# A change to a kernel

A Trainium2 kernel in raw Bass. Each change is traced through the code before it is run; then its result is given, and at the end why.

## The inputs

From the reference program:

~~~python
D_MODEL = 2048
BATCH = 1
SEQ = 128
DEPTH = 1
DEC_BATCH = 1
DEC_SEQ = 256
PAST_LEN = 128
GRID_W = 64
D_MIX = D_MODEL
GLA_WIDTH = D_MIX // 2
GLA_HEADS = 4
GLA_DV = GLA_WIDTH // GLA_HEADS
GLA_DK = GLA_DV // 2
GLA_KDIM = GLA_HEADS * GLA_DK
GLA_RANK = 16
GLA_TAU = 16.0
GLA_CHUNK = 64
HY_WIDTH = D_MIX - GLA_WIDTH
HY_ORDER = 2
HY_SHORT = 3
HY_BANDS = 16
HY_PE_DIM = 1 + 2 * HY_BANDS
HY_FILTER_HIDDEN = 64
HY_TARGET = 1e-2
HY_FAST_PCT = 0.3
HY_SLOW_PCT = 1.5
N_GROUPS = 4
EXP_PER_GROUP = 4
N_EXPERTS = N_GROUPS * EXP_PER_GROUP
TOP_K_IN_GROUP = 2
D_EXPERT = D_MODEL // 4
N_IN_COLS = 2 * GLA_KDIM + 2 * GLA_WIDTH + 2 * GLA_RANK + (HY_ORDER + 1) * HY_WIDTH
EPS = 1e-6
kernel_name = 'hybrid_gla_hyena_hmoe_diffusion_step'
~~~

The reference program's inputs, by name, type and shape:

~~~text
x_prompt: float32 [1, 128, 2048]
x_sample: float32 [1, 256, 2048]
c: float32 [1, 2048]
state_gla_fwd: float32 [1, 1, 4, 128, 256]
state_gla_bwd: float32 [1, 1, 4, 128, 256]
c_ctx: float32 [2048]
w_ada: float32 [1, 2048, 12288]
b_ada: float32 [1, 12288]
g_pre_mix: float32 [1, 2048]
g_post_mix: float32 [1, 2048]
g_pre_ffn: float32 [1, 2048]
g_post_ffn: float32 [1, 2048]
w_in: float32 [1, 2048, 6176]
w_dec_f: float32 [1, 16, 512]
b_dec_f: float32 [1, 512]
w_dec_b: float32 [1, 16, 512]
b_dec_b: float32 [1, 512]
g_gla: float32 [1, 256]
hy_conv_w: float32 [1, 3, 3072]
hy_conv_b: float32 [1, 3072]
hy_w1: float32 [1, 33, 64]
hy_b1: float32 [1, 64]
hy_w2: float32 [1, 64, 64]
hy_b2: float32 [1, 64]
hy_w3: float32 [1, 64, 4096]
hy_freq: float32 [1, 64]
hy_bias: float32 [1, 2, 1024]
g_hy: float32 [1, 1024]
w_out: float32 [1, 2048, 2048]
w_router_grp: float32 [1, 2048, 4]
b_router_grp: float32 [1, 4]
w_router_exp: float32 [1, 2048, 16]
b_router_exp: float32 [1, 16]
w_exp_gate: float32 [1, 16, 2048, 512]
w_exp_up: float32 [1, 16, 2048, 512]
w_exp_down: float32 [1, 16, 512, 2048]
~~~

## The kernel

This version passes the check below. Parts that the changes do not touch are left out, as marked.

~~~python
import math
from contextlib import ExitStack
import numpy as np
import concourse.bass as bass
from concourse import mybir
F32 = mybir.dt.float32
I32 = mybir.dt.int32
ALU = mybir.AluOpType
ACT = mybir.ActivationFunctionType
AX = mybir.AxisListType
P = 128
D = 2048
KT = D // P
SEQ, DEC = 128, 256
NT = (SEQ + DEC) // P
TOK = NT * P
# ... lines 17 to 21 left out
HYW = 1024
HALF = HYW // 2
BANDS, HID = 16, 64
PE_DIM = 1 + 2 * BANDS
# ... lines 26 to 29 left out
NCOL = 512
COL_Q, COL_K, COL_V, COL_G = 0, 512, 1024, 2048
COL_LR, COL_HY = 3072, 3104
SLOT = 4096
RING = 3
BLK = 64
# ... lines 36 to 42 left out
TILES = [[0], [1, 2]]
# ... lines 44 to 49 stand in the diff
    sel = np.zeros((P, 2, P), np.float32)
# ... lines 51 to 63 left out
    same = (i[:, None] // CHUNK) == (i[None, :] // CHUNK)
# ... lines 65 to 67 left out
    even, odd = np.outer(i, w), np.outer(i + 0.5, w)
    ahead = [np.cos(even), np.sin(even), np.cos(odd), np.sin(odd)]
    back = [m.T / n for m, n in zip(ahead[:2] + ahead, (P, P, 2 * P, 2 * P, 2 * P, 2 * P))]
    dft = np.stack(ahead + back, 1)
    pe, decay = np.zeros((PE_DIM, TOK), np.float32), np.zeros((P, NT, HYW), np.float32)
    bands = np.linspace(1e-4, BANDS - 1, BANDS, dtype=np.float32).astype(np.float64)
    rate = np.abs(np.linspace(math.log(1e-2) / 1.5, math.log(1e-2) / 0.3, HYW, dtype=np.float32))
    for tiles in TILES:
# ... lines 76 to 87 left out
    def op(self, ins, sem=None):
        sem = self.step if sem is None else sem
        ins.then_inc(sem, 1)
        self.n[sem.name] = self.n.get(sem.name, 0) + 1
        self.last = (sem, self.n[sem.name])
    def sync(self):
        self.e.wait_ge(*self.last)
ARENA = 26624
MIX = 6144
AT_ARENA = RING * SLOT
AT_HT = AT_ARENA + ARENA
AT_MOD = AT_HT + KT * TOK
# ... lines 100 to 103 left out
def build(nc, T):
    ctx = ExitStack()
    with ctx:
        def sb(name, shape, dt=F32):
            return ctx.enter_context(nc.sbuf_tensor("s_" + name, shape, dt))
        sems = {}
        def S(name):
            if name not in sems:
                sems[name] = ctx.enter_context(nc.semaphore(name))
            return sems[name]
# ... lines 114 to 116 left out
        hT = mem[:, AT_HT:AT_MOD].rearrange("p (k t) -> p k t", k=KT)
# ... lines 118 to 121 left out
        ones = sb("ones", [P, P])
# ... lines 123 to 126 left out
        colB = sb("colB", [P, 96])
        hdn = sb("hdn", [P, TOK])
        stat = sb("stat", [P, 64])
# ... lines 130 to 135 left out
        ident, tri = base[:, 0:P], base[:, P:2 * P]
        sel = base[:, 2 * P:4 * P].rearrange("p (c m) -> p c m", c=2)
# ... lines 138 to 144 left out
        ps = ctx.enter_context(nc.psum_tensor("ps", [P, 8, NCOL], F32))
        def region(start, *shape, rows=P):
            n = int(np.prod(shape))
            assert start + n <= ARENA, (start, n)
            v = arena[0:rows, start:start + n]
            if len(shape) == 1:
                return v
            names = "abcde"[:len(shape)]
            sizes = dict(zip(names, shape))
            return v.rearrange(f"p ({' '.join(names)}) -> p {' '.join(names)}", **sizes)
        x_sb = region(2 * MIX, NT, D)
        y_sb = region(3 * MIX, NT, D)
        h_tm = region(0, NT, D)
        w1s = region(24576, HID, rows=PE_DIM)
        w2s = region(24640, 2 * HID, rows=HID)
        pe_sb = region(24768, TOK, rows=PE_DIM)
        ftmp = region(23552, 2, TOK)
        rowsA = region(25856, P, rows=50)
        rowsB = region(25984, P, rows=96)
        reset = region(26112, TOK)
        one_col = region(26496, 2, 32)
        wlr = region(21504, KT, 2 * RANK)
# ... lines 167 to 172 stand in the diff
        Pb = [region(MIX + 3072 * d, HEADS, TOK) for d in range(2)]
        Bb = [region(MIX + 1536 + 3072 * d, HEADS, TOK) for d in range(2)]
        ksT = [region(2 * MIX + 1536 * d, NT, HEADS * DK) for d in range(2)]
        vtm = region(2 * MIX + 3072, NT, HEADS * DV)
        gtm = region(3 * MIX, NT, HEADS * DV)
# ... lines 178 to 194 stand in the diff
            return v.rearrange(f"p ({' '.join(names)}) -> p {' '.join(names)}", **dict(zip(names, shape)))
        wr = at(AT_GAIN, KT, 32)
# ... lines 197 to 233 left out
        h_dram = nc.dram_tensor("h_rows", [TOK, D], F32).ap()
# ... lines 235 to 240 stand in the diff
        def nth_read(reader, key):
            names = used[uses[key][0]]
            return sum(reader in uses[k][1] for k in names[:uses[key][2]])
        def wait_read(eng, reader, key):
            eng.wait_ge(S(f"free_{reader}{uses[key][0]}"), nth_read(reader, key))
        def take(pe, bank, key, readers=("dve",)):
            assert key not in uses, key
            if used[bank]:
                for r in uses[used[bank][-1]][1]:
                    wait_read(pe, r, used[bank][-1])
            uses[key] = (bank, readers, len(used[bank]) + 1)
            used[bank].append(key)
        def filled(key):
            return S(f"full{uses[key][0]}")
        def read(eng, key):
            bank, _, nth = uses[key]
            eng.wait_ge(S(f"full{bank}"), nth)
            return bank
        def freed(reader, key):
            return S(f"free_{reader}{uses[key][0]}")
# ... lines 261 to 270 left out
        def slot_done(ins, key=None):
# ... lines 272 to 295 left out
        def piece_src(n):
            q, a, b = chunk_place(n // PIECES)
            rows = n % PIECES * 2 * P
            cols = q * D + 2 * a * NCOL
# ... lines 300 to 315 left out
        def _(pe):
            mm, tr = nc.tensor.matmul, nc.tensor.transpose
            pe.wait_ge(S("in_base"), 16)
# ... lines 319 to 330 stand in the diff
                take(pe, bank, key)
                pe.wait_ge(S("chunk_ready"), m + 1)
                for c in range(2):
                    for j in range(2):
                        r = 32 * (2 * a + j)
                        mi = mm(ps[r:r + 32, bank, b * 256:(b + 1) * 256], one_col[:, c, :],
                                chunk_sums(m)[:, c, j * 256:(j + 1) * 256], start=(c == 0), stop=(c == 1),
                                skip_group_check=True)
                mi.then_inc(filled(key), 1)
            ada_at = [0]
            def ada_step():
# ... lines 342 to 344 left out
                for n in range(8):
# ... lines 346 to 351 left out
                    if k == KT - 1 and n == 3:
                        m.then_inc(filled(key), 1)
                slot_done(m, key if k == KT - 1 else None)
# ... lines 355 to 373 stand in the diff
                    m = tr(ps[:, bank, m_ * P:(m_ + 1) * P], mod[:, q, m_ * P:(m_ + 1) * P], ident)
                m.then_inc(filled(f"modT{q}"), 1)
# ... lines 376 to 379 left out
            def project_half(key, kind, w, col0, kh, readers=("act",), between=None, banks=(0, 1, 2, 3),
                             head=iter(()), turn=iter(())):
                n = 4 if kind == "fm" else NT
                v = next_slot(pe, w_block(w, kh * 8 * P, col0))
                for m_ in range(n):
                    bk = f"{key}_{m_}"
                    if kh == 0:
                        take(pe, banks[m_], bk, readers)
                    if m_ == 2 and between:
                        between()
                    for k in range(8):
                        kk = kh * 8 + k
                        if key == "q" and m_ == 0:
                            pe.wait_ge(S("h_modulated"), kk + 1)
                        if kind == "fm":
                            m = mm(ps[:, banks[m_], 0:TOK], v[:, k, m_ * P:(m_ + 1) * P], hT[:, kk, :],
                                   start=(kk == 0), stop=(kk == KT - 1))
                        else:
                            m = mm(ps[:, banks[m_], :], hT[:, kk, m_ * P:(m_ + 1) * P], v[:, k, :],
                                   start=(kk == 0), stop=(kk == KT - 1))
                        if k == 7 and (m_ < n - 1 or kh == 0):
                            if kh == 1:
                                m.then_inc(filled(bk), 1)
                            if m_ == n - 1:
                                slot_done(m)
                        elif k == 7:
                            slot_done(m, bk)
                        if (m_ * 8 + k + 1) % n == 0:
                            next(head, None)
                    next(turn, None)
                if (key, kh) in ADA_SUMS:
                    ada_sum(ADA_SUMS[key, kh])
# ... lines 412 to 459 left out
            def gla_output(h, t):
# ... lines 461 to 470 left out
                for d, c in inter:
                    r = CHUNK * (c % 2)
                    m = mm(ps[r:r + CHUNK, o, 0:DV], Pb[d][:, h, c * CHUNK:(c + 1) * CHUNK],
                           Sst[:, d, STATE_IN[d][c], :], start=False, stop=(d, c) == inter[-1],
                           skip_group_check=True)
                m.then_inc(filled(f"o{h}{t}"), 1)
# ... lines 477 to 485 left out
            def hy_turn(hb, part, banks=(2, 3, 2), chunk=None):
                for t in range(NT):
                    if t == 0:
                        wait_read(pe, "dve", f"hy{hb}{part}_3")
# ... lines 490 to 494 left out
                    m.then_inc(filled(key), 1)
                    if t == NT - 1 and chunk is not None:
                        ada_sum(chunk)
                    yield
# ... lines 499 to 530 stand in the diff
                    wait_read(pe, "act", f"zx{ho // 2}0{NT - 1}")
                for t, table, row, bank in ((0, COS, 0, 3), (0, SIN, 1, 2), (1, COS, 2, 4), (2, COS_ODD, 3, 7),
                                            (1, SIN, 4, 5), (2, SIN_ODD, 5, 6)):
                    transform(zx[:, 0, t, :], table, f"Z{ho}{row}", bank, ("act",) if t == 2 else ("dve",))
            def conv_back(ho):
                for t in range(NT):
                    pe.wait_ge(S("Y_ready"), 6 * ho + 2 * t + 2)
# ... lines 538 to 541 left out
                    m.then_inc(filled(f"c{ho}{t}"), 1)
            project_half("g1", "tm", w_in, COL_G + NCOL, 0)
            project_half("g1", "tm", w_in, COL_G + NCOL, 1, head=gla_head(0))
            for hb, part, ho in HYENA_BLOCKS:
                where = (f"hy{hb}{part}", "fm", w_in, COL_HY + part * HYW + hb * HALF)
                both = ("act", "dve")
# ... lines 548 to 557 left out
                if ho == 0:
                    project_half(*where, 0, both, turn=hy_turn(0, 1, (7, 7, 7), 11))
                else:
# ... lines 561 to 569 stand in the diff
            def turn_y(g, banks):
                pe.wait_ge(*((S("ygla_ready"), NT * HEADS), (S("yhy_ready"), NT))[g])
                for kt in range(8):
# ... lines 573 to 579 left out
                    m.then_inc(filled(f"yT{g}{kt}"), 1)
# ... lines 581 to 681 left out
            pe.sem_inc(S("x_turns"), 1)
# ... lines 683 to 793 left out
        def _(sp):
# ... lines 795 to 843 left out
            for t in range(NT):
                if t == NT - 1:
                    sp.wait_ge(filled("h223"), uses["h223"][2])
                    load_weights(1, 2)
                wait_read(sp, "act", f"h2{t}3")
                sp.dma_start(h_dram[t * P:(t + 1) * P, :], h_tm[:, t, :]).then_inc(S("h_stored"), 16)
# ... lines 850 to 865 left out
            for half in range(2):
                c = slice(half * (D // 2), (half + 1) * (D // 2))
                sp.wait_ge(S("out_ready"), half + 3)
# ... lines 869 to 871 left out
        def _(pool):
            g = Engine(pool, S("pool_step"))
# ... lines 874 to 880 stand in the diff
            for c in range(2):
# ... lines 882 to 890 left out
            for i, name in enumerate(("g_pre_mix", "g_post_mix", "g_pre_ffn", "g_post_ffn")):
# ... lines 892 to 897 stand in the diff
            pool.wait_ge(S("wdec_zero"), 1)
            for j in range(4):
# ... lines 900 to 913 stand in the diff
                else:
                    wait_read(pool, "dve", f"o{h - 1}2")
                for d, name in enumerate(("state_gla_fwd", "state_gla_bwd")):
                    pool.dma_start(Sst[:, d, 2, :], T[name][0, 0, h]).then_inc(S("in_s0"), 16)
                wait_read(pool, "dve", f"upd{h}11")
                for d, name in enumerate(("new_fwd", "new_bwd")):
                    pool.dma_start(T[name][0, 0, h], Sst[:, d, 1, :]).then_inc(S("state_out"), 16)
            for i in range(3):
                rows = slice((NE - 1) * BLK + i * DEC, (NE - 1) * BLK + (i + 1) * DEC)
                pool.dma_start(y_dram[rows, :], T["x_sample"][0]).then_inc(S("y_filled"), 16)
            pool.wait_ge(S("in_base"), 16)
            pool.dma_start(y_dram[Y_ROWS:Y_ROWS + 1, :].rearrange("o (r n) -> (o r) n", r=8), base[2:10, 2 * P:4 * P]
# ... lines 926 to 944 stand in the diff
                               ).then_inc(S("gate_rows"), 16)
            wait_read(pool, "dve", "c32")
            for t in range(NT):
                pool.dma_start(x_sb[:, t, :], x_rows[t]).then_inc(S("in_x_again"), 16)
# ... lines 949 to 961 left out
            pool.dma_start(br[:, 0:NG], T["b_router_grp"].broadcast_to([P, NG])).then_inc(S("in_router"), 16)
            pool.dma_start(br[:, NG:NG + NE], T["b_router_exp"].broadcast_to([P, NE])).then_inc(S("in_router"), 16)
# ... lines 964 to 967 left out
            def fetch(b):
                pool.wait_ge(S("x_turns"), b * 2 + 1)
# ... lines 970 to 1002 left out
        def _(act):
            a = Engine(act, S("act_step"))
# ... lines 1005 to 1018 stand in the diff
            act.wait_ge(S("sT_zero"), 1)
            for c in range(2):
                a.op(A(sT[:, :, c], colA[:, 16 * c:16 * c + 16], ACT.Silu), S("sT_ready"))
            act.wait_ge(S("sin_arg"), 1)
            a.op(A(ftmp[0:HID, 1, :], ftmp[0:HID, 0, :], ACT.Sin), S("hid_ready"))
            def squares(src, junk, col):
                a.sync()
                a.op(A(junk, src, ACT.Square, accum_out=stat[:, col:col + 1]))
            def roots(col, n, width):
# ... lines 1028 to 1049 stand in the diff
            for d in range(2):
                for h in range(HEADS):
# ... lines 1052 to 1113 left out
                conv_middle(0, 1, m_)
# ... lines 1115 to 1136 stand in the diff
                    key = f"yT{g}{kt}"
                    b = read(act, key)
# ... lines 1139 to 1146 left out
            def h_columns2(t, groups=(0, 2)):
                for g in groups:
                    b = read(act, f"h2T{t}{g}")
                    for i in range(4):
                        kt = 4 * g + i
# ... lines 1152 to 1251 left out
            for n, t in enumerate(ORDER):
                for half in range(2):
                    act.wait_ge(S("rows_up"), 2 * n + half + 1)
# ... lines 1255 to 1264 left out
        def _(dve):
# ... lines 1266 to 1268 left out
            def inverse_roots(col, n):
                rms_n[0] += 1
                dve.wait_ge(S("rms"), rms_n[0])
                v.op(ve.reciprocal(stat[:, col:col + n], stat[:, col:col + n]))
                v.sync()
# ... lines 1274 to 1281 stand in the diff
                v.op(ve.tensor_scalar(u, ps[0:n_rows, b, 0:TOK], fcol[0:n_rows, bcol:bcol + 1], fcol[0:n_rows, 2:3],
                                      ALU.add, ALU.mult),
                     freed("dve", key))
                v.sync()
                v.op(ve.tensor_scalar(n, u, 1 / (2 * math.pi), MAGIC, ALU.mult, ALU.add))
                v.sync()
                v.op(ve.tensor_scalar(n, n, MAGIC, None, ALU.subtract))
                v.sync()
                v.op(ve.scalar_tensor_tensor(out=u, in0=n, scalar=-TWO_PI_HI, in1=u, op0=ALU.mult, op1=ALU.add))
                v.sync()
                v.op(ve.scalar_tensor_tensor(out=u, in0=n, scalar=-TWO_PI_LO, in1=u, op0=ALU.mult, op1=ALU.add))
                v.sync()
                v.op(ve.tensor_scalar(u, u, PI_SAFE, -PI_SAFE, ALU.min, ALU.max), S("sin_arg"))
            dve.wait_ge(S("in_mlp"), 16 * 9)
            sine_argument("hid1", 0, HID)
            def mod_chunk(m):
# ... lines 1298 to 1301 left out
                r, cols = slice(64 * a, 64 * a + 64), slice(256 * h, 256 * h + 256)
# ... lines 1303 to 1318 left out
            def ada_steps():
                for m in range(CHUNKS):
# ... lines 1321 to 1324 left out
                    for i in range(PIECES):
                        n = PIECES * m + i
                        dve.wait_ge(S(f"piece{n % 4}"), 32 * (n // 4 + 1))
                        for k in range(2):
# ... lines 1329 to 1338 left out
                            if i == PIECES - 1 and k == 1:
                                v.sync()
                                dve.sem_inc(S("chunk_ready"), 1)
                            yield
            ada = ada_steps()
# ... lines 1344 to 1353 stand in the diff
                b = read(dve, f"modT{q}")
# ... lines 1355 to 1360 left out
            wait_read(dve, "act", f"xT{KT - 1}")
            for kt in range(KT):
                for c, toks in ((0, slice(0, SEQ)), (1, slice(SEQ, TOK))):
                    v.op(ve.tensor_scalar(hT[:, kt, toks], hT[:, kt, toks], modT[:, 1, c, kt:kt + 1],
# ... lines 1365 to 1370 stand in the diff
                    wait_read(dve, "act", f"la{d}{h}")
# ... lines 1372 to 1374 left out
            dve.wait_ge(S("pool_const"), 1)
# ... lines 1376 to 1440 left out
            def meanwhile(h, event):
                if h == 2:
                    run(1)
                    if event % 2 == 1:
                        short_conv(0, 0, event // 2)
                else:
                    run((2, 1, 2, 1, 1, 1, 2, 2)[event])
# ... lines 1448 to 1456 left out
            def short_conv(hb, part, m_):
# ... lines 1458 to 1463 left out
                for tap, w in ((0, colB[:, c:c + 1]), (2, colB[:, 48 + c:49 + c])):
# ... lines 1465 to 1468 left out
                    v.op(ve.scalar_tensor_tensor(out=yw[:, :, to(CHUNK)], in0=uw[:, :, fr(CHUNK)], scalar=w,
                                                 in1=yw[:, :, to(CHUNK)], op0=ALU.mult, op1=ALU.add),
# ... lines 1471 to 1523 stand in the diff
                v.op(ve.tensor_tensor(Yb[:, 0, :], Yb[:, 0, :], temps[0], ALU.subtract), S("Y_ready"))
                v.op(ve.tensor_tensor(Yb[:, 1, :], Yb[:, 1, :], temps[1], ALU.add), S("Y_ready"))
# ... lines 1526 to 1532 left out
                products(Yb[:, 2, :], Yb[:, 3, :], 2, temps[0], temps[2], (temps[1], temps[3]))
# ... lines 1534 to 1540 stand in the diff
                for i, (plus, minus) in enumerate(((temps[0], temps[4]), (temps[2], temps[1]))):
                    v.op(ve.tensor_tensor(Yb[:, 2 + i, :], plus, minus, ALU.add), S("Y_ready"))
                for i, (plus, minus) in enumerate(((temps[0], temps[4]), (temps[2], temps[1]))):
                    v.op(ve.tensor_tensor(Yb[:, 4 + i, :], plus, minus, ALU.subtract), S("Y_ready"))
            def gate_conv(ho):
                if ho == 1:
                    dve.wait_ge(S("state_out"), 32 * HEADS)
                for t in range(NT):
                    b = read(dve, f"c{ho}{t}")
                    dst = zx[:, 0, t, :] if ho % 2 == 0 else z2[:, t, ho // 2, :]
# ... lines 1551 to 1576 left out
            for hb, part, ho in HYENA_BLOCKS[2:]:
                if ho > 0:
                    long_conv(ho - 1)
# ... lines 1580 to 1589 stand in the diff
            inverse_roots(20, NT)
# ... lines 1591 to 1595 left out
            def h_columns2(t, groups=(1, 3)):
                for g in groups:
                    b = read(dve, f"h2T{t}{g}")
                    for i in range(4):
                        kt = 4 * g + i
# ... lines 1601 to 1816 left out
    T = {name: nc.dram_tensor("in_" + name, a.shape, mybir.dt.from_np(a.dtype), kind="ExternalInput").ap()
         for name, a in arrays.items()}
    for name, shape in _OUTS:
        T[name] = nc.dram_tensor("out_" + name, shape, F32, kind="ExternalOutput").ap()
# ... lines 1821 to 1823 left out
~~~

## The check

Each version is built for the chip and then run in the instruction-level simulator with its race detector on. The run must end, and the outputs must be finite and agree with the reference within bounds. A version can fail by a data race, a semaphore race, a deadlock, NaN or inf, wrong values, a read of memory that it has not written, or a refusal by the build. The simulator fills memory that was never written with NaN and refuses most reads of bytes that still belong to an earlier tile.

## Change 1, to the kernel above

~~~diff
--- before.py
+++ after.py
@@ -44,6 +44,8 @@
 NROW = 6
 COS, SIN, COS_ODD, SIN_ODD, BACK = 0, 1, 2, 3, 4
 NTAB = 10
+N_FILT = 4
+SPECTRUM_AT = (1, 3, 5, 0, 4, 2)
 def shape_constants():
     ident = np.eye(P, dtype=np.float32)
     tri = np.triu(np.ones((P, P), np.float32), 1)
@@ -167,6 +169,20 @@
         wdec = region(22016, 2, NCOL)
         lrT = region(23040, TOK)
         fcol = region(23424, 4)
+        decay = region(0, NT, HYW)
+        w3 = region(3072, 2, HYW)
+        ahead = region(5120, 4, P)
+        bias_rows = [region(25152, HALF), region(5632, HALF)]
+        scale_rows = [region(21504, HALF), region(22016, HALF)]
+        norm_part = region(22528, 2, P)
+        pick = region(22784, 4, P)
+        hT_flat = hT.rearrange("p k t -> p (k t)")
+        ff = [hT_flat[:, 0:3072].rearrange("p (t d n) -> p t d n", t=NT, d=2), region(MIX, NT, 2, HALF),
+              region(MIX + 3072, NT, 2, HALF), region(0, NT, 2, HALF)]
+        fs = [hT_flat[:, 3072:4608].rearrange("p (t n) -> p t n", t=NT), region(18432, NT, HALF),
+              region(19968, NT, HALF), region(3072, NT, HALF)]
+        other_abs = hT_flat[:, 4608:6144].rearrange("p (t n) -> p t n", t=NT)
+        x_junk = region(MIX + 3072, D)
         qf = region(0, HEADS, TOK)
         kf = region(1536, HEADS, TOK)
         Tb = [region(3072 + 1536 * d, HEADS, TOK) for d in range(2)]
@@ -178,17 +194,12 @@
         Sst = region(21504, 2, 6, DV)
         zx = region(0, 3, NT, HALF)
         hyT = region(4608, 4, TOK)
-        Gs = region(MIX, NROW, HALF)
-        ff = region(MIX + 3072, NT, 2, HALF)
+        spectrum = region(MIX, NROW, HALF)
+        Gs = [spectrum[:, i, :] for i in SPECTRUM_AT]
         Yb = region(MIX + 3072, NROW, HALF)
-        fs = region(MIX + 6144, NT, HALF)
-        temps = [fs[:, 0, :], fs[:, 1, :], fs[:, 2, :], region(15104, HALF), region(15616, HALF), region(17920, HALF)]
-        odd_rows = [temps[3], ff[:, 1, 1, :]]
+        temps = [region(i, HALF) for i in (12288, 12800, 13312, 15104, 15616, 17920)]
         dft = region(MIX + 7680, NTAB, P)
-        decay = region(16384, NT, HALF)
         z2 = region(21504, NT, 2, HALF)
-        w3 = region(24576, HALF)
-        biasr = region(25600, HALF)
         def at(start, *shape, rows=P):
             v = mem[0:rows, start:start + int(np.prod(shape))]
             names = "abc"[:len(shape)]
@@ -235,6 +246,7 @@
         y_dram = nc.dram_tensor("y_slots", [Y_ROWS + 1, D], F32).ap()
         gate_dram = nc.dram_tensor("gate_rows", [2, D], F32).ap()
         prompt_gate = nc.dram_tensor("prompt_gate", [1, D], F32).ap()
+        spec_dram = nc.dram_tensor("filter_spectra", [N_FILT, P, NROW * HALF], F32).ap()
         x_rows = [T["x_prompt"][0], T["x_sample"][0, 0:P], T["x_sample"][0, P:2 * P]]
         out_rows = [T["y_prompt"][0], T["y_sample"][0, 0:P], T["y_sample"][0, P:2 * P]]
         uses, used = {}, {b: [] for b in range(8)}
@@ -319,12 +331,6 @@
             pe.wait_ge(S("in_rowsA"), 16 * 6)
             take(pe, 5, "colA")
             tr(ps[:, 5, 0:50], rowsA, ident[0:50, 0:50]).then_inc(filled("colA"), 1)
-            pe.wait_ge(S("in_rowsB"), 32)
-            take(pe, 4, "colB")
-            tr(ps[:, 4, 0:96], rowsB, ident[0:96, 0:96]).then_inc(filled("colB"), 1)
-            pe.wait_ge(S("in_mlp"), 16 * 9)
-            take(pe, 3, "hid1")
-            mm(ps[0:HID, 3, 0:TOK], w1s, pe_sb, start=True, stop=True).then_inc(filled("hid1"), 1)
             def ada_sum(m):
                 q, a, b = chunk_place(m)
                 key, bank = chunk_key(m), 7
@@ -355,19 +361,107 @@
             def x_turn(kt):
                 take(pe, kt % 2, f"xT{kt}", ("act",))
                 for t in range(NT):
-                    m = tr(ps[:, kt % 2, t * P:(t + 1) * P], h_tm[:, t, kt * P:(kt + 1) * P], ident)
+                    m = tr(ps[:, kt % 2, t * P:(t + 1) * P], x_sb[:, t, kt * P:(kt + 1) * P], ident)
                 m.then_inc(filled(f"xT{kt}"), 1)
+            def x_turns(kts):
+                for kt in kts:
+                    x_turn(kt)
+            def hidden_layer(n):
+                take(pe, 3, f"hid{n}")
+                if n == 1:
+                    pe.wait_ge(S("in_mlp"), 16 * 9)
+                    m = mm(ps[0:HID, 3, 0:TOK], w1s, pe_sb, start=True, stop=True)
+                else:
+                    pe.wait_ge(S("hid_ready"), 1)
+                    m = mm(ps[:, 3, 0:TOK], w2s, ftmp[0:HID, 1, :], start=True, stop=True)
+                m.then_inc(filled(f"hid{n}"), 1)
+            def filter_taps(ho):
+                hb, o = divmod(ho, 2)
+                if ho == 0:
+                    pe.wait_ge(S("in_w3"), 32)
+                    pe.wait_ge(S("hdn_ready"), 1)
+                for t in range(NT):
+                    for d in range(2):
+                        half, key, bank = slice(HID * d, HID * (d + 1)), f"f{ho}{t}{d}", 2 + (2 * t + d) % 4
+                        take(pe, bank, key)
+                        mm(ps[:, bank, :], hdn[half, t * P:(t + 1) * P], w3[half, o, hb * HALF:(hb + 1) * HALF],
+                           start=True, stop=True).then_inc(filled(key), 1)
+            def filter_norms(ho):
+                if ho == 0:
+                    pe.wait_ge(S("pool_const"), 1)
+                pe.wait_ge(S("absf_ready"), NT * (ho + 1))
+                take(pe, 4, f"norm{ho}")
+                for s, tiles in enumerate(TILES):
+                    for t in tiles:
+                        for j in range(4):
+                            m = mm(ps[32 * j:32 * j + 32, 4, s * P:(s + 1) * P], ones[:, 0:32],
+                                   fs[ho][:, t, j * P:(j + 1) * P], start=(t == tiles[0]), stop=(t == tiles[-1]),
+                                   skip_group_check=True)
+                m.then_inc(filled(f"norm{ho}"), 1)
+            def filter_scales(ho):
+                pe.wait_ge(S("norm_inverted"), ho + 1)
+                if ho == 0:
+                    pe.wait_ge(S("pick_ready"), 1)
+                for s in range(2):
+                    bank = (5, 2)[s]
+                    take(pe, bank, f"R{ho}{s}", ("act",))
+                    for j in range(4):
+                        m = mm(ps[:, bank, j * P:(j + 1) * P], pick[:, j, :], norm_part[:, s, :], start=True, stop=True,
+                               skip_group_check=True)
+                    m.then_inc(filled(f"R{ho}{s}"), 1)
+            def filter_spectrum(ho):
+                if ho == 0:
+                    pe.wait_ge(S("in_ahead"), 16)
+                for t, table, row, bank in ((0, COS, 0, 3), (0, SIN, 1, 4), (1, COS, 2, 5), (2, COS_ODD, 3, 2),
+                                            (1, SIN, 4, 3), (2, SIN_ODD, 5, 4)):
+                    pe.wait_ge(S("fsd_ready"), 2 * NT * ho + 2 * t + 1 + table % 2)
+                    take(pe, bank, f"G{ho}{row}")
+                    mm(ps[:, bank, :], ahead[:, table, :], fs[ho][:, t, :] if table % 2 == 0 else ff[ho][:, t, 0, :],
+                       start=True, stop=True).then_inc(filled(f"G{ho}{row}"), 1)
             pe.wait_ge(S("sT_ready"), 2)
             for k in range(KT):
                 ada_step()
-                if k == KT - 8:
-                    pe.wait_ge(S("hid_ready"), 1)
-                    take(pe, 3, "hid2")
-                    mm(ps[:, 3, 0:TOK], w2s, ftmp[0:HID, 1, :], start=True, stop=True).then_inc(filled("hid2"), 1)
+                if k < 2:
+                    hidden_layer(k + 1)
+                elif k == 2:
+                    filter_taps(0)
+                elif k == 3:
+                    pe.wait_ge(S("in_rowsB"), 32)
+                    take(pe, 5, "colB")
+                    tr(ps[:, 5, 0:96], rowsB, ident[0:96, 0:96]).then_inc(filled("colB"), 1)
+                elif k == 4:
+                    filter_norms(0)
+                elif k == 5:
+                    filter_taps(1)
+                elif k == 6:
+                    filter_scales(0)
+                    filter_spectrum(0)
+                elif k == 7:
+                    filter_norms(1)
+                elif k == 8:
+                    filter_taps(2)
+                elif k == 9:
+                    filter_scales(1)
+                    filter_spectrum(1)
                     pe.wait_ge(S("x_scaled"), NT)
-                if KT - 8 <= k < KT - 1:
-                    for kt in range(3 * (k - KT + 8), min(KT, 3 * (k - KT + 8) + 3)):
-                        x_turn(kt)
+                    x_turns(range(0, 3))
+                elif k == 10:
+                    filter_norms(2)
+                    filter_taps(3)
+                    x_turns(range(3, 6))
+                elif k == 11:
+                    filter_scales(2)
+                    filter_spectrum(2)
+                    x_turns(range(6, 9))
+                elif k == 12:
+                    filter_norms(3)
+                    x_turns(range(9, 12))
+                elif k == 13:
+                    x_turns(range(12, 15))
+                elif k == 14:
+                    x_turns(range(15, KT))
+                    filter_scales(3)
+                    filter_spectrum(3)
             def mod_columns(q, bank):
                 take(pe, bank, f"modT{q}")
                 for m_ in range(4):
@@ -499,32 +593,9 @@
             def transform(src, table, key, bank, readers):
                 take(pe, bank, key, readers)
                 mm(ps[:, bank, :], dft[:, table, :], src, start=True, stop=True).then_inc(filled(key), 1)
-            def filter_taps(ho):
-                pe.wait_ge(S("in_w3"), 32 * (ho + 1))
-                if ho == 0:
-                    pe.wait_ge(S("hdn_ready"), 1)
-                for t in range(NT):
-                    for d in range(2):
-                        half, key = slice(HID * d, HID * (d + 1)), f"f{ho}{t}{d}"
-                        take(pe, (7, 4, 5, 6, 7, 4)[2 * t + d], key)
-                        mm(ps[:, uses[key][0], :], hdn[half, t * P:(t + 1) * P], w3[half, :], start=True,
-                           stop=True).then_inc(filled(key), 1)
-            def filter_norms(ho):
-                pe.wait_ge(S("absf_ready"), NT * (ho + 1))
-                for s, tiles in enumerate(TILES):
-                    take(pe, 5 + s, f"norm{ho}{s}")
-                    for t in tiles:
-                        m = mm(ps[:, 5 + s, :], ones[:, :], fs[:, t, :], start=(t == tiles[0]), stop=(t == tiles[-1]))
-                    m.then_inc(filled(f"norm{ho}{s}"), 1)
-            def filter_spectrum(ho):
+            def conv_ahead(ho):
                 if ho == 0:
                     pe.wait_ge(S("in_dft"), 16)
-                for t, table, row, bank in ((0, COS, 0, 4), (0, SIN, 1, 7), (1, COS, 2, 5), (2, COS_ODD, 3, 6),
-                                            (1, SIN, 4, 0), (2, SIN_ODD, 5, 1)):
-                    pe.wait_ge(S("fsd_ready"), 2 * NT * ho + 2 * t + 1 + table % 2)
-                    transform(fs[:, t, :] if table % 2 == 0 else ff[:, t, 0, :], table, f"G{ho}{row}", bank,
-                              ("act",) if t == 2 else ("dve",))
-            def conv_ahead(ho):
                 if ho % 2:
                     wait_read(pe, "dve", f"c{ho - 1}2")
                 else:
@@ -561,9 +632,7 @@
                     project_half(*where, 0, both)
                 if ho > 0:
                     conv_back(ho - 1)
-                filter_taps(ho)
-                project_half(*where, 1, readers=("act", "dve"), between=lambda: filter_norms(ho))
-                filter_spectrum(ho)
+                project_half(*where, 1, both)
                 for _ in hy_turn(hb, part):
                     pass
                 conv_ahead(ho)
@@ -874,7 +943,6 @@
             g.op(nc.gpsimd.memset(sT[:, :, :], 0.0), S("sT_zero"))
             g.op(nc.gpsimd.memset(mod[:, :, :], 0.0), S("rows_zero"))
             g.op(nc.gpsimd.memset(gain[:, :, :], 0.0), S("rows_zero"))
-            g.op(nc.gpsimd.memset(wdec, 0.0), S("wdec_zero"))
             g.op(nc.gpsimd.memset(ones[:, :], 1.0))
             g.op(nc.gpsimd.memset(one_col[:, :, :], 0.0))
             g.sync()
@@ -892,6 +960,41 @@
                 for c in range(2):
                     pool.dma_start(gain[c:P:32, i, :], T[name].rearrange("a (j n) -> (a j) n", j=4)
                                    ).then_inc(S("in_rows"), 16)
+            def load_bias(ho):
+                hb, o = divmod(ho, 2)
+                pool.dma_start(bias_rows[ho % 2], T["hy_bias"][0, o:o + 1, hb * HALF:(hb + 1) * HALF].broadcast_to([P, HALF])
+                               ).then_inc(S(f"in_bias{ho % 2}"), 16)
+            def taps_combined(ho):
+                pool.wait_ge(filled(f"norm{ho}"), uses[f"norm{ho}"][2])
+                g.op(nc.gpsimd.memset(ff[ho][0:1, 0:2, 1, :], 0.0))
+                g.sync()
+                for t in range(NT):
+                    plus, minus = ff[ho][:, t, 0, :], ff[ho][:, t, 1, :]
+                    g.op(nc.gpsimd.tensor_tensor(fs[ho][:, t, :], plus, minus, ALU.add), S("fsd_ready"))
+                    g.op(nc.gpsimd.tensor_tensor(plus, plus, minus, ALU.subtract), S("fsd_ready"))
+            def spectrum_combined(ho):
+                pool.wait_ge(S("spec_parts"), ho + 1)
+                for even, odd, minus in ((ff[ho][:, 2, 1, :], fs[ho][:, 0, :], ff[ho][:, 2, 0, :]),
+                                         (ff[ho][:, 0, 0, :], fs[ho][:, 2, :], ff[ho][:, 1, 0, :])):
+                    g.op(nc.gpsimd.tensor_tensor(minus, even, odd, ALU.subtract), S("spec_whole"))
+                    g.op(nc.gpsimd.tensor_tensor(even, even, odd, ALU.add), S("spec_whole"))
+            def store_spectrum(ho):
+                pool.wait_ge(S("spec_whole"), 4 * (ho + 1))
+                pool.dma_start(spec_dram[ho], ff[ho].rearrange("p t d n -> p (t d n)")).then_inc(S(f"spec_out{ho}"), 16)
+            load_bias(0)
+            load_bias(1)
+            taps_combined(0)
+            spectrum_combined(0)
+            load_bias(2)
+            store_spectrum(0)
+            taps_combined(1)
+            spectrum_combined(1)
+            load_bias(3)
+            taps_combined(2)
+            spectrum_combined(2)
+            taps_combined(3)
+            spectrum_combined(3)
+            g.op(nc.gpsimd.memset(wdec, 0.0), S("wdec_zero"))
             pool.wait_ge(S("h_modulated"), 1)
             pool.dma_start(wlr, w_in[:, COL_LR:COL_LR + 2 * RANK].rearrange("(k p) n -> p k n", p=P)
                            ).then_inc(S("in_lr"), 16)
@@ -900,14 +1003,9 @@
                 r = 32 * j
                 pool.dma_start(wdec[r:r + RANK, 0, :], T["w_dec_f"][0]).then_inc(S("in_dec"), 16)
                 pool.dma_start(wdec[r + RANK:r + 2 * RANK, 1, :], T["w_dec_b"][0]).then_inc(S("in_dec"), 16)
+            for ho in range(1, N_FILT):
+                store_spectrum(ho)
             pool.dma_start(masks[:, :, :], T["k_masks"]).then_inc(S("in_masks"), 16)
-            w3v = T["hy_w3"][0].rearrange("h (d o c) -> h d o c", d=2, o=2)
-            def load_w3(hb, o):
-                for d in range(2):
-                    pool.dma_start(w3[HID * d:HID * (d + 1), :], w3v[:, d, o, hb * HALF:(hb + 1) * HALF]
-                                   ).then_inc(S("in_w3"), 16)
-            pool.wait_ge(S("hdn_ready"), 1)
-            load_w3(0, 0)
             for h in range(HEADS):
                 if h == 0:
                     pool.wait_ge(S("ks_ready"), 2)
@@ -926,19 +1024,12 @@
                            ).then_inc(S("y_filled"), 16)
             wait_read(pool, "dve", "o32")
             wait_read(pool, "act", "o32")
-            pool.dma_start(decay, T["k_decay"][:, :, 0:HALF]).then_inc(S("in_decay"), 16)
             pool.dma_start(dft, T["k_dft"].rearrange("p (i m) -> p i m", m=P)).then_inc(S("in_dft"), 16)
-            for hb in range(2):
-                for o in range(2):
-                    ho = 2 * hb + o
-                    cols = slice(hb * HALF, (hb + 1) * HALF)
-                    if ho > 0:
-                        pool.wait_ge(S("taps_read"), ho)
-                        load_w3(hb, o)
-                        if ho == 2:
-                            pool.dma_start(decay, T["k_decay"][:, :, cols]).then_inc(S("in_decay"), 16)
-                        pool.wait_ge(S("G_done"), ho)
-                    pool.dma_start(biasr, T["hy_bias"][0, o:o + 1, cols].broadcast_to([P, HALF])).then_inc(S("in_bias"), 16)
+            for ho in range(N_FILT):
+                pool.wait_ge(S(f"spec_out{ho}"), 16)
+                if ho > 0:
+                    pool.wait_ge(S("G_read"), ho)
+                pool.dma_start(spectrum.rearrange("p r n -> p (r n)"), spec_dram[ho]).then_inc(S("in_spectrum"), 16)
             pool.wait_ge(S("mod_ready"), 2)
             for c in range(2):
                 pool.dma_start(gate_dram[c].rearrange("(j n) -> j n", j=4), mod[c:P:32, 2, :]
@@ -1005,14 +1096,19 @@
             A = nc.scalar.activation
             def load(dst, src, sem):
                 act.dma_start(dst, src).then_inc(S(sem), 16)
-            load(rowsB[0:72, :], T["hy_conv_w"][0].rearrange("j (m p) -> (j m) p", p=P), "in_rowsB")
-            load(rowsB[72:96, :], T["hy_conv_b"][0].rearrange("(m p) -> m p", p=P), "in_rowsB")
             b2, freq = T["hy_b2"].rearrange("a h -> h a"), T["hy_freq"].rearrange("a h -> h a")
             for dst, src in ((w1s, T["hy_w1"][0]), (w2s[:, 0:HID], T["hy_w2"][0]), (w2s[:, HID:2 * HID], T["hy_w2"][0]),
                              (pe_sb, T["k_pe"]), (fcol[0:HID, 0:1], T["hy_b1"].rearrange("a h -> h a")),
                              (fcol[0:HID, 1:2], b2), (fcol[HID:P, 1:2], b2), (fcol[0:HID, 2:3], freq),
                              (fcol[HID:P, 2:3], freq)):
                 load(dst, src, "in_mlp")
+            w3v = T["hy_w3"][0].rearrange("h (d n) -> h d n", d=2)
+            for d in range(2):
+                load(w3[HID * d:HID * (d + 1), :, :].rearrange("p o n -> p (o n)"), w3v[:, d, :], "in_w3")
+            load(decay, T["k_decay"], "in_decay")
+            load(ahead.rearrange("p i m -> p (i m)"), T["k_dft"][:, 0:4 * P], "in_ahead")
+            load(rowsB[0:72, :], T["hy_conv_w"][0].rearrange("j (m p) -> (j m) p", p=P), "in_rowsB")
+            load(rowsB[72:96, :], T["hy_conv_b"][0].rearrange("(m p) -> m p", p=P), "in_rowsB")
             for t in range(NT):
                 load(x_sb[:, t, :], x_rows[t], "in_x")
             wait_read(act, "dve", "colA")
@@ -1028,22 +1124,48 @@
                 a.sync()
                 s = stat[:, col:col + n]
                 a.op(A(s, s, ACT.Sqrt, bias=stat[:, 62:63], scale=1.0 / width), S("rms"))
-            act.wait_ge(S("in_x"), 16 * NT)
-            for t in range(NT):
-                squares(x_sb[:, t, :], h_tm[:, t, :], t)
-            act.wait_ge(S("eps_ready"), 1)
-            roots(0, NT, D)
-            act.wait_ge(S("sin_arg"), 2)
-            a.op(A(hdn[:, :], ftmp[:, 0, :], ACT.Sin), S("hdn_ready"))
-            def h_columns(name):
-                for kt in range(KT):
-                    b = read(act, f"{name}{kt}")
-                    a.op(A(hT[:, kt, :], ps[:, b, 0:TOK], ACT.Copy), freed("act", f"{name}{kt}"))
-            h_columns("xT")
             def copy_out(key, dst, func=ACT.Copy):
                 b = read(act, key)
                 n = dst.shape[-1]
                 a.op(A(dst, ps[:, b, 0:n], func), freed("act", key))
+            act.wait_ge(S("sin_arg"), 2)
+            a.op(A(hdn[:, :], ftmp[:, 0, :], ACT.Sin), S("hdn_ready"))
+            def tap_sizes(ho):
+                for t in range(NT):
+                    for d in range(2):
+                        wait_read(act, "dve", f"f{ho}{t}{d}")
+                        if d == 1 and ho > 0:
+                            act.wait_ge(S("absf_ready"), NT * ho)
+                        a.op(A((fs[ho], other_abs)[d][:, t, :], ff[ho][:, t, d, :], ACT.Abs), S("abs_done"))
+            def scales_out(ho):
+                for i in range(2):
+                    copy_out(f"R{ho}{i}", scale_rows[i])
+            def x_columns(kts):
+                for kt in kts:
+                    b = read(act, f"xT{kt}")
+                    if kt == 0:
+                        act.wait_ge(S("spec_out0"), 16)
+                    if kt == 12:
+                        act.wait_ge(S("absf_ready"), NT * N_FILT)
+                    a.op(A(hT[:, kt, :], ps[:, b, 0:TOK], ACT.Copy), freed("act", f"xT{kt}"))
+            tap_sizes(0)
+            act.wait_ge(S("in_x"), 16 * NT)
+            for t in range(NT):
+                squares(x_sb[:, t, :], x_junk, t)
+            act.wait_ge(S("eps_ready"), 1)
+            roots(0, NT, D)
+            tap_sizes(1)
+            scales_out(0)
+            tap_sizes(2)
+            scales_out(1)
+            x_columns(range(0, 3))
+            tap_sizes(3)
+            x_columns(range(3, 6))
+            scales_out(2)
+            x_columns(range(6, KT))
+            scales_out(3)
+            for ho in range(1, N_FILT):
+                act.wait_ge(S(f"spec_out{ho}"), 16)
             for m_ in range(4):
                 copy_out(f"q_{m_}", qf[:, m_, :])
             copy_out("lr", lrT)
@@ -1115,22 +1237,15 @@
             for t in range(NT):
                 rows_out(0, 1, t)
             for hb, part, ho in HYENA_BLOCKS[2:]:
-                if ho is not None:
-                    for t in range(NT):
-                        for d in range(2):
-                            wait_read(act, "dve", f"f{ho}{t}{d}")
-                            a.op(A((fs, Gs)[d][:, t, :], ff[:, t, d, :], ACT.Abs), S("abs_done"))
                 for m_ in range(4):
                     conv_middle(hb, part, m_)
-                for i in range(2):
-                    copy_out(f"G{ho}{3 + 2 * i}", odd_rows[i])
                 if hb == 1:
                     wait_read(act, "dve", f"c{ho - 1}2")
                 for t in range(NT):
                     rows_out(hb, part, t)
                 for i in range(2):
-                    if i == 0:
-                        act.wait_ge(S("G_done"), ho + 1)
+                    if i == 0 and ho > 0:
+                        act.wait_ge(S("Y_ready"), 6 * ho)
                     copy_out(f"Z{ho}{3 + 2 * i}", temps[2 + i])
             def y_columns(g):
                 for kt in range(8):
@@ -1274,8 +1389,7 @@
             v.op(ve.memset(stat[:, 62:63], EPS), S("eps_ready"))
             b = read(dve, "colA")
             v.op(ve.tensor_copy(colA[:, :], ps[:, b, 0:50]), freed("dve", "colA"))
-            b = read(dve, "colB")
-            v.op(ve.tensor_copy(colB[:, :], ps[:, b, 0:96]), freed("dve", "colB"))
+            v.op(ve.tensor_copy(pick, ident[:, 0:P:32].unsqueeze(2).to_broadcast([P, 4, P])), S("pick_ready"))
             def sine_argument(key, bcol, n_rows):
                 b = read(dve, key)
                 u, n = ftmp[0:n_rows, 0, :], ftmp[0:n_rows, 1, :]
@@ -1344,10 +1458,57 @@
             def run(n):
                 for _ in range(n):
                     next(ada)
+            sine_argument("hid2", 1, P)
+            def tap_products(ho):
+                hb = ho // 2
+                if ho == 0:
+                    dve.wait_ge(S("in_decay"), 16)
+                for t in range(NT):
+                    for d in range(2):
+                        key = f"f{ho}{t}{d}"
+                        b = read(dve, key)
+                        v.op(ve.tensor_tensor(ff[ho][:, t, d, :], ps[:, b, :], decay[:, t, hb * HALF:(hb + 1) * HALF],
+                                              ALU.mult), freed("dve", key))
+                for t in range(NT):
+                    dve.wait_ge(S("abs_done"), 2 * (NT * ho + t + 1))
+                    v.op(ve.tensor_tensor(fs[ho][:, t, :], fs[ho][:, t, :], other_abs[:, t, :], ALU.add), S("absf_ready"))
+            def invert_norms(ho):
+                b = read(dve, f"norm{ho}")
+                if ho > 0:
+                    wait_read(dve, "act", f"R{ho - 1}1")
+                v.op(ve.reciprocal(norm_part.rearrange("p s n -> p (s n)"), ps[:, b, 0:2 * P]), freed("dve", f"norm{ho}"))
+                v.sync()
+                dve.sem_inc(S("norm_inverted"), 1)
+            def spectrum_parts(ho):
+                f, q = ff[ho], fs[ho]
+                for row, s_, dst in ((0, 0, f[:, 0, 1, :]), (1, 0, f[:, 1, 1, :]), (2, 1, f[:, 2, 1, :]),
+                                     (3, 1, q[:, 0, :]), (4, 1, f[:, 0, 0, :]), (5, 1, q[:, 2, :])):
+                    b = read(dve, f"G{ho}{row}")
+                    wait_read(dve, "act", f"R{ho}{s_}")
+                    if row < NT:
+                        dve.wait_ge(S("fsd_ready"), 2 * NT * ho + 2 * row + 2)
+                    v.op(ve.tensor_tensor(dst, ps[:, b, :], scale_rows[s_], ALU.mult), freed("dve", f"G{ho}{row}"))
+                v.sync()
+                dve.wait_ge(S(f"in_bias{ho % 2}"), 16 * (ho // 2 + 1))
+                for i, dst in enumerate((f[:, 0, 1, :], f[:, 2, 1, :])):
+                    v.op(ve.tensor_tensor(dst, dst, bias_rows[ho % 2], ALU.add), S("spec_parts") if i == 1 else None)
+            tap_products(0)
+            b = read(dve, "colB")
+            v.op(ve.tensor_copy(colB[:, :], ps[:, b, 0:96]), freed("dve", "colB"))
+            invert_norms(0)
+            tap_products(1)
+            spectrum_parts(0)
             inverse_roots(0, NT)
             for t in range(NT):
-                v.op(ve.tensor_scalar(h_tm[:, t, :], x_sb[:, t, :], stat[:, t:t + 1], None, ALU.mult), S("x_scaled"))
-            sine_argument("hid2", 1, P)
+                v.op(ve.tensor_scalar(x_sb[:, t, :], x_sb[:, t, :], stat[:, t:t + 1], None, ALU.mult), S("x_scaled"))
+            invert_norms(1)
+            tap_products(2)
+            spectrum_parts(1)
+            invert_norms(2)
+            tap_products(3)
+            spectrum_parts(2)
+            invert_norms(3)
+            spectrum_parts(3)
             mod_row(0)
             mod_row(1)
             def mod_columns(q, i):
@@ -1365,6 +1526,8 @@
                                           modT[:, 0, c, kt:kt + 1], ALU.mult, ALU.add),
                          S("h_modulated") if c == 1 else None)
             run(26)
+            for ho in range(1, N_FILT):
+                dve.wait_ge(S(f"spec_out{ho}"), 16)
             for d in range(2):
                 for h in range(HEADS):
                     b = read(dve, f"la{d}{h}")
@@ -1471,53 +1634,14 @@
                          freed("dve", key) if tap == 2 else None)
                     if tap == 0:
                         v.sync()
-            def filter_sums(ho, meanwhile):
-                dve.wait_ge(S("in_decay"), 16 * (ho // 2 + 1))
-                for t in range(NT):
-                    for d in range(2):
-                        key = f"f{ho}{t}{d}"
-                        b = read(dve, key)
-                        v.op(ve.tensor_tensor(ff[:, t, d, :], ps[:, b, :], decay[:, t, :], ALU.mult), freed("dve", key))
-                v.sync()
-                dve.sem_inc(S("taps_read"), 1)
-                for t in range(NT):
-                    dve.wait_ge(S("abs_done"), 2 * (NT * ho + t + 1))
-                    v.op(ve.tensor_tensor(fs[:, t, :], fs[:, t, :], Gs[:, t, :], ALU.add), S("absf_ready"))
-                v.op(ve.memset(ff[0:1, 0:2, 1, :], 0.0))
-                v.sync()
-                meanwhile()
-                dve.wait_ge(filled(f"norm{ho}1"), uses[f"norm{ho}1"][2])
-                for t in range(NT):
-                    v.op(ve.tensor_tensor(fs[:, t, :], ff[:, t, 0, :], ff[:, t, 1, :], ALU.add), S("fsd_ready"))
-                    v.op(ve.tensor_tensor(ff[:, t, 0, :], ff[:, t, 0, :], ff[:, t, 1, :], ALU.subtract), S("fsd_ready"))
-                for s in range(2):
-                    b = read(dve, f"norm{ho}{s}")
-                    v.op(ve.reciprocal(temps[4 + s], ps[:, b, :]), freed("dve", f"norm{ho}{s}"))
-            def filter_spectrum(ho):
-                dve.wait_ge(S("in_bias"), 16 * (ho + 1))
-                for row in range(2):
-                    b = read(dve, f"G{ho}{row}")
-                    v.op(ve.tensor_tensor(Gs[:, row, :], ps[:, b, :], temps[4], ALU.mult), freed("dve", f"G{ho}{row}"))
-                for i in range(2):
-                    e = read(dve, f"G{ho}{2 + 2 * i}")
-                    wait_read(dve, "act", f"G{ho}{3 + 2 * i}")
-                    v.op(ve.tensor_tensor(Gs[:, 2 + i, :], ps[:, e, :], odd_rows[i], ALU.add))
-                    v.op(ve.tensor_tensor(Gs[:, 4 + i, :], ps[:, e, :], odd_rows[i], ALU.subtract),
-                         freed("dve", f"G{ho}{2 + 2 * i}"))
-                    v.sync()
-                    for row in (2 + i, 4 + i):
-                        v.op(ve.tensor_tensor(Gs[:, row, :], Gs[:, row, :], temps[5], ALU.mult))
-                v.sync()
-                for row in (0, 2, 4):
-                    v.op(ve.tensor_tensor(Gs[:, row, :], Gs[:, row, :], biasr, ALU.add), S("G_done") if row == 4 else None)
-                v.sync()
             def products(re, im, g, out_re, out_im, swap, re_read=None, im_read=None):
-                v.op(ve.tensor_tensor(out_re, re, Gs[:, g, :], ALU.mult))
-                v.op(ve.tensor_tensor(swap[0], im, Gs[:, g + 1, :], ALU.mult))
-                v.op(ve.tensor_tensor(out_im, re, Gs[:, g + 1, :], ALU.mult), re_read)
-                v.op(ve.tensor_tensor(swap[1], im, Gs[:, g, :], ALU.mult), im_read)
+                v.op(ve.tensor_tensor(out_re, re, Gs[g], ALU.mult))
+                v.op(ve.tensor_tensor(swap[0], im, Gs[g + 1], ALU.mult))
+                v.op(ve.tensor_tensor(out_im, re, Gs[g + 1], ALU.mult), re_read)
+                v.op(ve.tensor_tensor(swap[1], im, Gs[g], ALU.mult), im_read)
                 v.sync()
             def long_conv(ho):
+                dve.wait_ge(S("in_spectrum"), 16 * (ho + 1))
                 zr, zi = read(dve, f"Z{ho}0"), read(dve, f"Z{ho}1")
                 products(ps[:, zr, :], ps[:, zi, :], 0, Yb[:, 0, :], Yb[:, 1, :], temps[0:2],
                          freed("dve", f"Z{ho}0"), freed("dve", f"Z{ho}1"))
@@ -1534,7 +1658,7 @@
                 v.op(ve.tensor_tensor(temps[0], temps[0], temps[1], ALU.subtract))
                 v.op(ve.tensor_tensor(temps[2], temps[2], temps[3], ALU.add))
                 v.sync()
-                products(Yb[:, 4, :], Yb[:, 5, :], 4, temps[4], temps[1], (temps[5], temps[3]))
+                products(Yb[:, 4, :], Yb[:, 5, :], 4, temps[4], temps[1], (temps[5], temps[3]), None, S("G_read"))
                 v.op(ve.tensor_tensor(temps[4], temps[4], temps[5], ALU.subtract))
                 v.op(ve.tensor_tensor(temps[1], temps[1], temps[3], ALU.add))
                 v.sync()
@@ -1580,10 +1704,9 @@
                     if ho == 2:
                         mod_chunk(12)
                     gate_conv(ho - 1)
-                filter_sums(ho, lambda: run(4))
+                run(4)
                 for m_ in range(4):
                     short_conv(hb, part, m_)
-                filter_spectrum(ho)
             long_conv(3)
             run(8)
             gate_conv(3)
~~~

### Trace

1. The diff in order.
 - Constants: `N_FILT`, `SPECTRUM_AT`.
 - Regions: `decay` 0..3072, `w3` 3072..5120, `ahead` 5120..5632, `bias_rows` at 25152 and 5632, `scale_rows` at 21504 and 22016, `norm_part` 22528, `pick` 22784..23296. `ff[0]`, `fs[0]` and `other_abs` fill hT. `ff[1]` is 6144, `ff[2]` 9216, `ff[3]` 0; `fs[1..3]` are 18432, 19968, 3072; `x_junk` is 9216..11264.
 - `Gs` becomes a list of rows of `spectrum`; `temps` keeps its first addresses; `spec_dram` is new.
 - PE: filter work moves into the ada loop, banks 2 to 5, with x turns in banks 0 and 1.
 - Pool: bias loads, tap sums, spectrum sums, stores; `wdec` memset later; `in_spectrum` loads.
 - ACT: new loads, `tap_sizes`, `scales_out`, split `x_columns`, `Y_ready` wait.
 - DVE: `pick`, `tap_products`, `invert_norms`, `spectrum_parts`, in-place x scaling, `spec_out` waits, `G_read`.

2. Does `ff[3]` destroy `decay` early? `tap_products(3)` reads `decay[:, t, 512:1024]`, at 1024t+512. `ff[3][:, t, 0]` is 1024t..1024t+512, the hb=0 half, last used for ho=1. `ff[3][:, t, 1]` equals its own input elementwise and comes after the d=0 product. Closed.

3. Does `fs[3]` destroy `w3`? It covers 3072..4608. `filter_taps(3)` has hb=1, o=1, hence columns 4608..5120. `filter_taps(2)` read 3584..4096 earlier on PE, and ACT first waits for DVE's read of `f300`. No overlap is live.

4. hT sharing. `x_columns` writes kt 0..7 over `ff[0]` and kt 8..11 over `fs[0]`; kt=0 waits `spec_out0` 16, whose store waits `spec_whole` 4. kt 12 starts at 4608, `other_abs`, and waits `absf_ready` 12. Between filters `tap_sizes` waits `NT * ho` before reusing `other_abs`. `x_junk` over `ff[2]`: DVE passes `inverse_roots(0, NT)`, which waits for `rms`, before `tap_products(2)`.

5. Small tables. `norm_part[32j, s, n]` is the inverse norm for column 128j+n. `pick[p, j, m]` is `ident[p, 32j]`, so R row m column 128j+n is that value. Norm matmuls: s=0 starts and stops in quadrant j; s=1 starts at t=1, clearing only finished s=0 bits, then t=2 adds. The Trainium skill (PSUM) says `first_mm` clears bits per bank and quadrant, not data, so columns 0..128 survive. All 128 partitions and 256 columns are written before `reciprocal`.

6. Spectrum rows. `(1,3,5,0,4,2)` maps Gs[0] to f[0,1]=G0, Gs[1] to f[1,1]=G1, Gs[2] to f[2,1]=G2+G3, Gs[3] to f[0,0]=G4+G5, Gs[4] to f[2,0]=G2-G3, Gs[5] to f[1,0]=G4-G5. Bias enters f[0,1] and the even part f[2,1] before Pool's sum and difference, so rows 0, 2, 4 carry it, as in the removed code. Rows 0 and 1 use scale 0, the rest scale 1. Values agree.

7. Overwrites in `spectrum_parts(0)`. Destinations f[0,1], f[1,1], f[2,1] wait `fsd_ready` 2, 4, 6. Row 3 writes fs[0], read by G0; row 4 writes f[0,0], read by G1; row 5 writes fs[2], read by G3; all three were already filled and read. Pool then writes f[2,0] and f[1,0], read by G5 and G4, after `spec_parts` 1.

8. Can `scales_out(1)` overwrite scales still being read? R10 needs `norm_inverted` 2, sent by `invert_norms(1)` after `spectrum_parts(0)`, which has a `v.sync()`. `norm_part` reuse waits for ACT's read of `R{ho-1}1`. `load_bias(2)` follows `spec_parts` 1, and `load_bias(3)` follows 2; DVE waits 32 on each bias semaphore for the second use. Ordered.

9. Pool on Pool: the memset of partition 0 is followed by `g.sync()`. `fs = plus + minus` then in-place `plus - minus` has no read after write, but it overwrites `plus`, which the first reads, with no wait between them. `tensor_tensor` operands are all SBUF, legal for that engine.

10. Deadlock, first trips. taps0 takes banks 2,3,4,5,2,3; DVE frees each in order. colB takes 5 after f011, norm0 takes 4 after f010; DVE reads colB and norm0 before taps1 needs those banks. scales0 takes 5 and 2 after f111 and f120. ACT's order is tap_sizes(0), squares, tap_sizes(1), scales_out(0); DVE's `spectrum_parts(0)` needs these, Pool's sums, PE's G products and the bias load.

11. Middle trip. PE: scales1, spec1, x0..2, norms2, taps3, x3..5. x5 needs x3 freed by ACT, behind `tap_sizes(3)`, which needs f3 reads and `absf_ready` 9, both already fed. DVE: invert(1), taps2, parts(1), invert(2), taps3, the order in which PE fills them. Last trip: norms3 needs `absf_ready` 12, scales3 follows x15, and ACT reads R3 after x15. Pool reaches tap sums 3 after `spec_parts` 3. No cycle. Whether `ada_step` holds bank 2 is in omitted lines.

12. The `wdec` memset 22016..23040 covers `scale_rows[1]`, `norm_part` and part of `pick`. Pool has passed `spec_parts` 4, which follows R3 and G3. `wlr` over `scale_rows[0]` follows too. `lrT` over `pick` comes from a later PE product.

13. Stores 1 to 3 are issued after `h_modulated`. ACT waits for `spec_out1..3` before `qf` is written, DVE before its la loop and `Pb`. `h_modulated` precedes DVE's waits, so they can be met. The reload waits `spec_out{ho}` and `G_read` ho; `G_read` sits on the last product, while the last read of Gs[5] is one operation earlier in DVE's FIFO. Each `in_spectrum` load is consumed before the next starts, so full counts identify one transfer.

14. Removed waits. For ho=0 ACT no longer waits `G_done` before writing temps[2] (13312) and temps[3] (15104). These lie over `ksT` and `vtm`; Z03 comes from PE after its GLA matmuls, so reading Z03 orders the write. For ho>0, `Y_ready` 6*ho covers the prior temps; hb=1 also waits c{ho-1}2.

15. Weighing: no printed line leads to a failure. The riskiest new access is `x_columns` writing hT over filter 0 and `other_abs`, closed by `act.wait_ge(S("spec_out0"), 16)` and `absf_ready` 12. Residual risk lies in omitted users of banks, `temps` or the reused regions. The forecast is a pass.

Verdict before the run: it passes the check (chance of passing: 80 in 100).

### Result

The version passed the check. It also gave the right result on a Trainium2 chip.

## Why change 1 passed

A near version failed with a data race:

~~~text
PsumBankConflict: PSUM bank conflict (core 0): PE WRITE(ps) and the earlier PE WRITE(ps) both use PSUM bank 5, partitions 0-31, and nothing orders them: the earlier instruction is PE instruction #85 and engine PE is only synchronized with PE instructions through #74. PSUM collision: two Tensor Engine matmuls from different row tiles (stationary operands at SBUF partitions 0 and 32, tiling mode 32x128) write the same PSUM bank quadrant (partitions 0-127 and 0-127) without ordering. The PE array runs different row tiles of one tiling mode concurrently; on trn2 this is NRT error 1004 (PSUM_COLLISION) at 4 or more fp32 columns per matmul and silently wrong sums at 1-2 columns.
[cut]
~~~

From that version to this one:

~~~diff
--- before.py
+++ after.py
@@ -176,4 +176,5 @@
         scale_rows = [region(21504, HALF), region(22016, HALF)]
         norm_part = region(22528, 2, P)
+        pick = region(22784, 4, P)
         hT_flat = hT.rearrange("p k t -> p (k t)")
         ff = [hT_flat[:, 0:3072].rearrange("p (t d n) -> p t d n", t=NT, d=2), region(MIX, NT, 2, HALF),
@@ -400,10 +401,12 @@
             def filter_scales(ho):
                 pe.wait_ge(S("norm_inverted"), ho + 1)
+                if ho == 0:
+                    pe.wait_ge(S("pick_ready"), 1)
                 for s in range(2):
                     bank = (5, 2)[s]
                     take(pe, bank, f"R{ho}{s}", ("act",))
                     for j in range(4):
-                        m = mm(ps[:, bank, j * P:(j + 1) * P], sel[32 * j:32 * j + 2, 0, :],
-                               norm_part[32 * j:32 * j + 2, s, :], start=True, stop=True, skip_group_check=True)
+                        m = mm(ps[:, bank, j * P:(j + 1) * P], pick[:, j, :], norm_part[:, s, :], start=True, stop=True,
+                               skip_group_check=True)
                     m.then_inc(filled(f"R{ho}{s}"), 1)
             def filter_spectrum(ho):
@@ -1387,4 +1390,5 @@
             b = read(dve, "colA")
             v.op(ve.tensor_copy(colA[:, :], ps[:, b, 0:50]), freed("dve", "colA"))
+            v.op(ve.tensor_copy(pick, ident[:, 0:P:32].unsqueeze(2).to_broadcast([P, 4, P])), S("pick_ready"))
             def sine_argument(key, bcol, n_rows):
                 b = read(dve, key)
@@ -1482,4 +1486,6 @@
                     b = read(dve, f"G{ho}{row}")
                     wait_read(dve, "act", f"R{ho}{s_}")
+                    if row < NT:
+                        dve.wait_ge(S("fsd_ready"), 2 * NT * ho + 2 * row + 2)
                     v.op(ve.tensor_tensor(dst, ps[:, b, :], scale_rows[s_], ALU.mult), freed("dve", f"G{ho}{row}"))
                 v.sync()
~~~

The easiest place to break was the broadcast of the inverted norms in `filter_scales`. The near version built each 128-column piece of `R{ho}{s}` from `sel[32 * j:32 * j + 2, 0, :]` and `norm_part[32 * j:32 * j + 2, s, :]`. For j = 0 and 1 the operands start at SBUF partitions 0 and 32, while both outputs cover `ps[:, bank, ...]` in bank 5. The message gives exactly those start partitions and that bank; the first pair, inside `R00`, is likely.

The message states the deciding rule: matmuls of different row tiles of one tiling mode run concurrently and must not write one PSUM bank quadrant unordered. The Trainium skill's PSUM page agrees, so disjoint columns give no protection.

Here `pick[:, j, :]` and `norm_part[:, s, :]` both span 128 partitions, so all four matmuls use one full-height row tile. `pick` holds `ident[:, 0:P:32]` broadcast, so row 32j alone is selected. The other rows are multiplied by zero, which is safe only if they are finite. `filter_norms` writes all four 32-partition blocks and both 128-column halves before `reciprocal` reads 2 * P columns of every partition. `pick` itself is ordered by `pe.wait_ge(S("pick_ready"), 1)`.

The diff also adds a wait on `fsd_ready` in `spectrum_parts`, which is no part of the reported conflict. It orders DVE's writes of `f[:, 0, 1, :]`, `f[:, 1, 1, :]` and `f[:, 2, 1, :]` after Pool's subtractions that read them; step 7 of the trace covers it.

The trace in hindsight. The forecast was right. Step 5 came nearest the deciding place: it derives what `pick` selects and shows that all 128 partitions and 256 columns of the norms are written. It checks values only. It does not ask which row tiles write banks 5 and 2, and step 15 names `x_columns` as the riskiest access instead, so the risk that the near version met was left unweighed. Step 11 left bank use in `ada_step` to omitted lines, and step 15 did the same for other users of `temps` and the reused regions; the clean run and the correct chip result settle those doubts for this version.

To carry over. When a change adds matmuls whose operands start at different 32-partition offsets, check whether their outputs share a PSUM bank and quadrant, even at disjoint columns. If full-height operands with a zero selector are used, check that every row multiplied by zero is written and finite.
